# A change to a kernel

A Trainium2 kernel in Tile. Each change is traced through the code before it is run; then its result is given, and at the end why.

## The inputs

From the reference program:

~~~python
D_MODEL = 1024
BATCH = 1
SEQ = 1024
DEPTH = 2
DEC_BATCH = 8
DEC_SEQ = 8
PAST_LEN = 512
PAGE_SIZE = 128
N_META = 16
N_A_LAYERS = DEPTH // 2
N_B_LAYERS = DEPTH - N_A_LAYERS
H_A = 8
DK_A = D_MODEL // (2 * H_A)
DV_A = D_MODEL // H_A
CHUNK_A = 64
GATE_CAP = 15.0
H_B = 16
DH_B = D_MODEL // H_B
Q_BLOCK = 128
D_FF = -(-8 * D_MODEL // (3 * 256)) * 256
EPS = 1e-6
kernel_name = 'fox_mlstm_yoco_step'
_drawn_inputs = setup_inputs
def setup_inputs(seed: int = 0) -> dict:
    key = jax.random.key(seed)
    ks = jax.random.split(key, 32)
    f32 = jnp.float32
    n_pages = PAST_LEN // PAGE_SIZE
    n_phys = (DEC_BATCH * n_pages * 5) // 4
    HK, HV, HD = H_A * DK_A, H_A * DV_A, H_B * DH_B
    def nrm(k, shape, scale=1.0):
        return jax.random.normal(k, shape, f32) * scale
    def gain(k, shape):
        return 1.0 + 0.05 * jax.random.normal(k, shape, f32)
    page_table = jax.random.permutation(ks[8], n_phys)[:DEC_BATCH * n_pages].reshape(DEC_BATCH, n_pages).astype(jnp.int32)
    return {
        'x_prompt': nrm(ks[0], (BATCH, SEQ, D_MODEL)),
        'x_sample': nrm(ks[1], (DEC_BATCH, DEC_SEQ, D_MODEL)),
        'state_C': nrm(ks[2], (N_A_LAYERS, DEC_BATCH, H_A, DK_A, DV_A), 0.5),
        'state_n': nrm(ks[3], (N_A_LAYERS, DEC_BATCH, H_A, DK_A), 0.5),
        'state_m': nrm(ks[4], (N_A_LAYERS, DEC_BATCH, H_A)),
        'cache_k': nrm(ks[5], (n_phys, PAGE_SIZE, H_B, DH_B)),
        'cache_v': nrm(ks[6], (n_phys, PAGE_SIZE, H_B, DH_B)),
        'cache_logf': jax.nn.log_sigmoid(3.0 + nrm(ks[7], (n_phys, PAGE_SIZE, H_B))),
        'page_table': page_table,
        'meta_tokens': nrm(ks[9], (N_META, D_MODEL)),
        'norm_a': gain(ks[10], (N_A_LAYERS, D_MODEL)),
        'w_in_a': nrm(ks[11], (N_A_LAYERS, D_MODEL, 2 * HK + 2 * HV + 2 * H_A), D_MODEL ** -0.5),
        'b_ig_a': nrm(ks[12], (N_A_LAYERS, H_A), 0.5),
        'b_fg_a': 3.0 + nrm(ks[13], (N_A_LAYERS, H_A), 0.5),
        'mh_norm_a': gain(ks[14], (N_A_LAYERS, H_A, DV_A)),
        'w_out_a': nrm(ks[15], (N_A_LAYERS, HV, D_MODEL), HV ** -0.5),
        'norm_kv': gain(ks[16], (D_MODEL,)),
        'w_kvf': nrm(ks[17], (D_MODEL, 2 * HD + H_B), D_MODEL ** -0.5),
        'b_fg_b': 3.0 + nrm(ks[18], (H_B,), 0.5),
        'k_norm_b': gain(ks[19], (DH_B,)),
        'norm_b': gain(ks[20], (N_B_LAYERS, D_MODEL)),
        'w_qo_b': nrm(ks[21], (N_B_LAYERS, D_MODEL, HD + D_MODEL), D_MODEL ** -0.5),
        'q_norm_b': gain(ks[22], (N_B_LAYERS, DH_B)),
        'w_out_b': nrm(ks[23], (N_B_LAYERS, HD, D_MODEL), HD ** -0.5),
        'norm_ffn': gain(ks[24], (DEPTH, D_MODEL)),
        'w_gate_up': nrm(ks[25], (DEPTH, D_MODEL, 2 * D_FF), D_MODEL ** -0.5),
        'w_down': nrm(ks[26], (DEPTH, D_FF, D_MODEL), D_FF ** -0.5),
        'norm_final': gain(ks[27], (D_MODEL,)),
    }
def setup_inputs(seed=0):
    import zlib
    import numpy as np
    out = dict(_drawn_inputs(seed))
    spreads = {}
    factors = {'cache_logf': 2.945, 'norm_b': 8.0, 'q_norm_b': 8.0}
    for name, (base, spread) in spreads.items():
        noise = np.random.default_rng([zlib.crc32(name.encode()), seed]).standard_normal(out[name].shape)
        drawn = base * np.exp(spread * noise) if base else spread * noise
        out[name] = __import__('jax').numpy.asarray(drawn.astype(out[name].dtype))
    for name, factor in factors.items():
        out[name] = (out[name] * factor).astype(out[name].dtype)
    return out
~~~

## The kernel

This version passes the check below. Parts that the changes do not touch are left out, as marked.

~~~python
from contextlib import ExitStack
import concourse.bass as bass
import concourse.tile as tile
from concourse import mybir
from concourse.masks import make_identity
F32 = mybir.dt.float32
F32R = mybir.dt.float32r
I32 = mybir.dt.int32
AF = mybir.ActivationFunctionType
ALU = mybir.AluOpType
AX = mybir.AxisListType
PSUM = bass.MemoryType.PSUM
DRAM = bass.MemoryType.DRAM
P = 128
D = 1024
KT = D // P
NB, NQ = 8, 8
NS = NB * NQ
NM = 16
SEQ = 1024
T0 = NS + NM
T = T0 + SEQ
NP = NM + SEQ
TT = [(0, T0)] + [(T0 + P * i, T0 + P * (i + 1)) for i in range(SEQ // P)]
NT = len(TT)
GRP = [(0, 1, 2), (3, 4, 5), (6, 7, 8)]
TS = [(TT[g[0]][0], TT[g[-1]][1]) for g in GRP]
SL = max(b - a for a, b in TS)
HA, DK, DV = 8, 64, 128
HB, DH = 16, 64
DFF = 2816
NF = DFF // P
PAGE, NPG = 128, 4
PAST = PAGE * NPG
EPS = 1e-6
CAP = 15.0
NEG = -1.0e30
G_A, G_F, G_KV, G_B, G_FIN, G_MH = 0, 8, 24, 32, 40, 48
NG = 56
class Net:
    def __init__(self, ctx, tc, I, O):
        self.ctx, self.tc, self.nc, self.I, self.O = ctx, tc, tc.nc, I, O
        self.n = 0
    def pool(self, name, bufs=1, **kw):
# ... lines 45 to 47 left out
    def uid(self, s):
        self.n += 1
        return f"{s}_{self.n}"
    def mm3(self, ps, sh, sl, mh, ml, first, last):
        mm = self.nc.tensor.matmul
        mm(ps, sh, mh, start=first, stop=False)
        mm(ps, sh, ml, start=False, stop=False)
        mm(ps, sl, mh, start=False, stop=last)
    def consts(self):
        nc, I = self.nc, self.I
        c = self.ctx.enter_context(self.pool("const"))
        self.dram = self.ctx.enter_context(self.tc.tile_pool(name="scr", bufs=1, space=DRAM))
        self.c = c
        self.ident = c.tile([P, P], F32, name="ident")
# ... lines 62 to 67 left out
        self.cqP = c.tile([P, 8, HB], F32, name="cqP")
# ... lines 69 to 84 left out
    def load_w(self, pieces, g=None, nk=KT):
# ... lines 86 to 97 left out
        hi = self.wp.tile([P, nk, n], F32R, name=self.uid("whi"), tag="whi", bufs=self.wbufs[1])
        lo = self.wp.tile([P, nk, n], F32R, name=self.uid("wlo"), tag="wlo", bufs=self.wbufs[1])
        self.split(raw, hi, lo)
        return hi, lo
    def split(self, src, hi, lo):
        self.nc.scalar.copy(hi, src)
        self.nc.vector.tensor_tensor(out=lo, in0=src, in1=hi.bitcast(F32), op=ALU.subtract)
# ... lines 105 to 122 left out
        self.X[t] = tuple(
            self.xp.tile([P, KT, n], F32R, name=self.uid(f"x{t}{s}"), tag=f"x{t}{s}") for s in "hl"
        )
# ... lines 126 to 130 left out
        xh, xl = self.X[t]
        return xh[:, k, a:b], xl[:, k, a:b]
    def fm_cols(self, ps, wh, wl, t):
        xh, xl = self.X[t]
# ... lines 135 to 142 left out
        for i, (t0, t1) in enumerate(TT):
# ... lines 144 to 152 left out
        t0, t1 = TS[t]
# ... lines 154 to 163 left out
                s = sp.tile([P, SL], F32, name=self.uid("ns"), tag="ns")[:, :n]
# ... lines 165 to 168 left out
        ps = pp.tile([P, 512], F32, name=self.uid("nps"), tag="n", bufs=1)
# ... lines 170 to 182 left out
        xh, xl = self.new_x(t)
# ... lines 184 to 197 left out
        for t0, t1 in TS:
# ... lines 199 to 201 left out
        nc, tc, I, O, ctx = self.nc, self.tc, self.I, self.O, self.ctx
        self.consts()
        self.hD = self.dram.tile([P, KT, T], F32, name="hD")
        self.X = {}
# ... lines 206 to 251 left out
    nc, I = self.nc, self.I
# ... lines 253 to 255 left out
        for i, (t0, t1) in enumerate(TT):
# ... lines 257 to 290 left out
    nc, I, O = self.nc, self.I, self.O
# ... lines 292 to 341 left out
def cache_prep(self):
    nc, I = self.nc, self.I
# ... lines 344 to 346 left out
    with self.pool("cp") as sp, self.pool("cpp", space=PSUM) as pp:
# ... lines 348 to 354 left out
        cs = sp.tile([P, PAST], F32, name="cs")
        lt = sp.tile([P, PAST], F32, name="csl")
        on = sp.tile([P, PAST], F32, name="cso")
        ps = pp.tile([P, 512], F32, name="csps")
        for n in range(NPG):
            nc.tensor.transpose(ps[:, n * P : n * P + P], lp[:, n].rearrange("p b h -> p (b h)"), self.ident)
        nc.scalar.activation(lt, ps, AF.Copy, scale=-1.0)
# ... lines 362 to 367 left out
def recurrence(self, kp, v, gates, qkD):
    nc, I, O = self.nc, self.I, self.O
    tm, den, ssq = self.fin
    if True:
        bias = kp.tile([P, 16], F32, name="gbias")
        nc.scalar.dma_start(bias[:, :8], I["b_ig_a"][0].partition_broadcast(P))
        nc.scalar.dma_start(bias[:, 8:], I["b_fg_a"][0].partition_broadcast(P))
        m0 = kp.tile([HA, NB], F32, name="m0")
# ... lines 376 to 378 left out
        for j in range(4):
            for a in range(2):
                nc.gpsimd.affine_select(out=selP[:, j, a * 64 : a * 64 + 64], in_=selP[:, j, a * 64 : a * 64 + 64],
                                        compare_op=ALU.not_equal, fill=1.0, base=-(2 * j + a), pattern=[[0, 64]],
                                        channel_multiplier=1)
        selS = kp.tile([NS, 4, P], F32, name="selS")
        nc.gpsimd.memset(selS, 0.0)
        for j in range(4):
            for a in range(2):
                nc.gpsimd.affine_select(out=selS[:, j, a * 64 : a * 64 + 64], in_=selS[:, j, a * 64 : a * 64 + 64],
                                        compare_op=ALU.not_equal, fill=1.0, base=-((2 * j + a) * 8 + 7),
                                        pattern=[[0, 64]], channel_multiplier=1)
        cap = kp.tile([P, P], F32, name="cap")
        nc.gpsimd.memset(cap, 0.0)
        nc.gpsimd.affine_select(out=cap, in_=cap, compare_op=ALU.is_ge, fill=NEG, base=0, pattern=[[1, P]],
                                channel_multiplier=-1)
        cap0 = kp.tile([T0, T0], F32, name="cap0")
        nc.gpsimd.memset(cap0, 0.0)
        nc.gpsimd.affine_select(out=cap0, in_=cap0, compare_op=ALU.is_ge, fill=NEG, base=0, pattern=[[1, T0]],
                                channel_multiplier=-1)
        c4 = cap0[:, :NS].rearrange("p (b t) -> p b t", t=NQ)
        nc.gpsimd.affine_select(out=c4, in_=c4, compare_op=ALU.is_ge, fill=NEG, base=0, pattern=[[-8, 8], [0, 8]],
                                channel_multiplier=1)
        nc.gpsimd.affine_select(out=cap0[:, NS:], in_=cap0[:, NS:], compare_op=ALU.is_ge, fill=NEG, base=-NS,
                                pattern=[[0, NM]], channel_multiplier=1)
        bm = kp.tile([NS, NB], F32, name="bm")
        nc.gpsimd.memset(bm, 1.0)
        nc.gpsimd.affine_select(out=bm, in_=bm, compare_op=ALU.is_ge, fill=0.0, base=0, pattern=[[-8, 8]],
                                channel_multiplier=1)
        nc.gpsimd.affine_select(out=bm, in_=bm, compare_op=ALU.is_ge, fill=0.0, base=7, pattern=[[8, 8]],
                                channel_multiplier=-1)
# ... lines 410 to 413 left out
        with self.pool("rowsA") as rp, self.pool("rowsAp", bufs=2, space=PSUM) as pp:
# ... lines 415 to 421 left out
            for dst, src in ((li, gates[:, :, :8]), (lf, lf_)):
                for q in range(3):
                    ps = pp.tile([HA, 512], F32, name=self.uid("rps"), tag="r")
                    i0 = (0, 3, 6)[q]
                    base = TT[i0][0]
# ... lines 427 to 452 left out
            sm = lambda a: a[:, :NS].rearrange("p (c t) -> p c t", t=NQ)
# ... lines 454 to 500 left out
def chunk(self, i, rp, pp, kp, C, v, qkD, eD, wD, tm, mask, wcP, den, ssq, sp=None, wcS=None, bm=None):
    nc, I, O = self.nc, self.I, self.O
    t0, t1 = TT[i]
    L = t1 - t0
# ... lines 505 to 520 left out
        ps = pp.tile([P, 512], F32, name="n0p", tag="sps", bufs=2)
# ... lines 522 to 527 left out
    at = eb
# ... lines 529 to 558 left out
        ps = pp.tile([P, DV + 1], F32, name=f"cp{i}{j}", tag="cps")
# ... lines 560 to 570 left out
        ps = pp.tile([P, 2, DV + 1], F32, name=f"nps{i}{g}", tag="nps", bufs=3)
# ... lines 572 to 618 left out
        ps = pp.tile([P, P], F32, name="nnp", tag="cps")
# ... lines 620 to 626 left out
def norm_heads(self, t, v, rp):
# ... lines 628 to 637 left out
    nc.scalar.activation(f, f, AF.Sqrt, scale=1.0 / DV, bias=self.eps)
    nc.vector.reciprocal(f, f)
    nc.vector.tensor_tensor(out=f, in0=f, in1=rd, op=ALU.mult)
    for x, i in enumerate(GRP[t]):
        L = TT[i][1] - TT[i][0]
# ... lines 643 to 645 left out
def gate_heads(self, v, ogD):
    nc = self.nc
    with self.pool("gh", bufs=3) as gp, self.pool("ghp", bufs=3, space=PSUM) as pp:
        for t, grp in enumerate(GRP):
            yh, yl = self.new_x(t)
            g0, g1 = TS[t]
            n = g1 - g0
            for h in range(HA):
                og = gp.tile([P, SL], F32, name=self.uid("ogc"), tag="ogc", bufs=4)
# ... lines 655 to 665 left out
def ffn(self, H, l, after):
    nc, I = self.nc, self.I
    wg, wd = I["w_gate_up"][l], I["w_down"][l]
    CH = 2
    with self.pool(f"ffn{l}", bufs=2) as fp, self.pool(f"ffnp{l}", bufs=3, space=PSUM) as pp:
        acts = {}
        def gate_up(f):
            ah = fp.tile([P, T], F32R, name=f"ah{l}_{f}", tag="ah", bufs=4)
            al = fp.tile([P, T], F32R, name=f"al{l}_{f}", tag="al", bufs=4)
            ss = []
            for u in range(2):
                c0 = u * DFF + f * P
# ... lines 678 to 691 left out
        def down(c, after=None):
# ... lines 693 to 718 left out
def final(self, H, t, gr, sp, pp):
    nc, O = self.nc, self.O
    for i in GRP[t]:
        t0, t1 = TT[i]
        L = t1 - t0
        o = sp.tile([P, D], F32, name=self.uid("of"), tag="nq", bufs=2)
        ps = pp.tile([P, 2, 512], F32, name=self.uid("fin"), tag="n", bufs=1)
        r = sp.tile([P, 3], F32, name=self.uid("fr"), tag="fr", bufs=2)
        for g in range(2):
            for k in range(4):
                nc.tensor.transpose(ps[:L, g, k * P : k * P + P], H[:, 4 * g + k, t0:t1], self.ident)
        for g in range(2):
            nc.scalar.activation(o[:L, g * 512 : g * 512 + 512], ps[:L, g], AF.Square, accum_out=r[:L, g : g + 1])
        nc.vector.tensor_tensor(out=r[:L, 2:3], in0=r[:L, 0:1], in1=r[:L, 1:2], op=ALU.add)
        nc.scalar.activation(r[:L, 2:3], r[:L, 2:3], AF.Sqrt, scale=1.0 / D, bias=self.eps[:L])
        nc.vector.reciprocal(r[:L, 2:3], r[:L, 2:3])
        for g in range(2):
            gs = slice(g * 512, g * 512 + 512)
            nc.vector.scalar_tensor_tensor(out=o[:L, gs], in0=ps[:L, g], scalar=r[:L, 2:3], in1=gr[:L, gs],
                                           op0=ALU.mult, op1=ALU.mult)
        if i == 0:
            nc.sync.dma_start(O["y_sample"].rearrange("b t d -> (b t) d"), o[:NS])
        else:
            nc.sync.dma_start(O["y_prompt"][0, (i - 1) * P : i * P], o)
@_add(Net)
def phase_b(self, ys):
# ... lines 745 to 761 stand in the diff
            nc.gpsimd.dma_start(so[:, cs], t[:NS, 0, :])
            nc.gpsimd.dma_start(po[:NM, cs], t[NS:T0, 0, :])
            nc.gpsimd.dma_start(po[NM:, cs].rearrange("(i p) d -> p i d", p=P), t[:, 1:, :])
        flat = lambda a: a.rearrange("t h d -> t (h d)")
        for c in (3, 0, 1, 2):
            vs = fp.tile([P, NT, 256], F32, name=f"vst{c}", tag="vst", bufs=1)
            def evac(i, m, ps):
                nc.scalar.copy(vs[:m, i, :], ps[:m, :256])
                if c == 3:
                    nc.scalar.copy(lf[:m, i, :], ps[:m, 256:272])
# ... lines 772 to 783 stand in the diff
                ss = fp.tile([P, NT, 4], F32, name=self.uid("ss"), tag="ss")
                nc.gpsimd.memset(ss, 1.0)
                def evac(i, m, ps):
                    nc.scalar.copy(raw[:m, i, :], ps[:m, :256])
                    sq = fp.tile([P, 256], F32, name=self.uid("sqb"), tag="sqb")
                    nc.scalar.activation(sq[:m], ps[:m, :256], AF.Square)
                    nc.vector.tensor_reduce(out=ss[:m, i, :], in_=sq[:m].rearrange("p (h d) -> p h d", d=DH),
                                            op=ALU.add, axis=AX.X)
# ... lines 792 to 813 stand in the diff
    with ExitStack() as cw, self.pool("spp") as sp, self.pool("sp2", bufs=2) as s2, self.pool("gb", bufs=3) as fp, \
            self.pool("spps", bufs=2, space=PSUM) as pp:
        self.wpools(cw, 2, 3)
        self.attend_sample(sp, s2, pp, *self.sample_prep(sp), ys)
        for m in range(8):
            wh, wl = self.load_w([wqo[:, D + m * P : D + (m + 1) * P]], G_B)
            for t, (t0, t1) in enumerate(TS):
                ps = pp.tile([P, 512], F32, name=self.uid("bps"), tag="b", bufs=3)
                self.fm_cols(ps[:, : t1 - t0], wh, wl, t)
                s = fp.tile([P, SL], F32, name=self.uid("ogb"), tag="ogb")
                nc.scalar.activation(s[:, : t1 - t0], ps[:, : t1 - t0], AF.Sigmoid)
                nc.gpsimd.dma_start(self.og2D[m, :, t0:t1], s[:, : t1 - t0])
@_add(Net)
def forget(self, lf):
    nc, I, O = self.nc, self.I, self.O
    with self.pool("fg") as fp, self.pool("fgp", bufs=1, space=PSUM) as pp:
        bf = fp.tile([P, HB], F32, name="bf")
        nc.scalar.dma_start(bf, I["b_fg_b"].partition_broadcast(P))
        nc.vector.tensor_tensor(out=lf, in0=lf, in1=bf.unsqueeze(1).broadcast_to([P, NT, HB]), op=ALU.add)
        self.log_sigmoid(fp, lf, [P, NT, HB], "B")
        nc.gpsimd.dma_start(O["s_logf"].rearrange("b t h -> (b t) h"), lf[:NS, 0, :])
        nc.gpsimd.dma_start(self.lfD, lf[:NS, 0, :])
        nc.gpsimd.dma_start(O["p_logf"][0, :NM], lf[NS:T0, 0, :])
        nc.gpsimd.dma_start(O["p_logf"][0, NM:].rearrange("(i p) h -> p i h", p=P), lf[:, 1:, :])
        lt = fp.tile([HB, T], F32, name="ltB")
        for q in range(3):
            ps = pp.tile([HB, 512], F32, name=f"fgps{q}", tag="fg")
            g0, g1 = TS[q]
# ... lines 842 to 845 left out
        on = fp.tile([HB, NP], F32, name="onB")
# ... lines 847 to 850 left out
        ps = pp.tile([P, 8, HB], F32, name="fgcq", tag="fg")
# ... lines 852 to 855 left out
def softmax_rows(self, pool, s, n, mx, cq, tag, bufs=3):
    nc = self.nc
    L = s.shape[0]
    nb = pool.tile([P, 3], F32, name=self.uid("nb"), tag=f"nb{tag}", bufs=bufs)[:L]
    nc.vector.scalar_tensor_tensor(out=nb[:, 0:1], in0=mx, scalar=cq, in1=cq, op0=ALU.subtract, op1=ALU.subtract,
                                   reverse0=True)
    nc.scalar.activation(s[:, :n], s[:, :n], AF.Exp, bias=nb[:, 0:1], accum_out=nb[:, 1:2])
    nc.vector.reciprocal(nb[:, 2:3], nb[:, 1:2])
    nc.gpsimd.tensor_tensor(out=s[:, :n], in0=s[:, :n], in1=nb[:, 2:3].broadcast_to([L, n]), op=ALU.mult)
@_add(Net)
def sample_prep(self, sp):
    nc, I, O = self.nc, self.I, self.O
# ... lines 868 to 871 left out
    on = sp.tile([P, NQ], F32, name="cson")
# ... lines 873 to 880 left out
    cq = sp.tile([P, NB], F32, name="cqS")
# ... lines 882 to 891 left out
    return cq, ncn
@_add(Net)
def row_mask(self, tmp, out, n):
    nc = self.nc
    for h in range(P // n):
        x = tmp[:, h, :]
        nc.gpsimd.memset(x, 0.0)
        nc.gpsimd.affine_select(out=x, in_=x, compare_op=ALU.is_ge, fill=NEG, base=-n * h, pattern=[[-1, n]],
                                channel_multiplier=1)
        nc.gpsimd.affine_select(out=x, in_=x, compare_op=ALU.is_ge, fill=NEG, base=n * h + n - 1, pattern=[[0, n]],
                                channel_multiplier=-1)
    nc.vector.tensor_reduce(out=out, in_=tmp.rearrange("p h t -> p t h"), op=ALU.max, axis=AX.X)
@_add(Net)
def attend_sample(self, sp, s2, pp, cq, ncn, Y):
    nc, I, O = self.nc, self.I, self.O
    NK = PAST + NS
    dm = sp.tile([P, 4, DH], F32, name="dm")
    nc.gpsimd.memset(dm, 1.0)
    for c in range(4):
        x = dm[32 * c : 32 * c + 32]
        nc.gpsimd.affine_select(out=x, in_=x, compare_op=ALU.is_ge, fill=0.0, base=0, pattern=[[-8, 4], [0, DH]],
                                channel_multiplier=1)
        nc.gpsimd.affine_select(out=x, in_=x, compare_op=ALU.is_ge, fill=0.0, base=7, pattern=[[8, 4], [0, DH]],
# ... lines 915 to 929 stand in the diff
        for z in range(2):
            r = slice(z * 64, z * 64 + 64)
            for u in range(2):
                c = (2 * u + z) * NQ
                nc.vector.tensor_copy(Q[r, u::2, c : c + NQ], qt[r, u::2, bs])
        ps = pp.tile([P, PAST], F32, name=f"sps{b}", tag="s", bufs=1)
        vb = []
        for n in range(NPG):
            pg = self.pages[b * NPG + n]
            kp = s2.tile([P, D], F32, name=f"kp{b}{n}", tag="kp", bufs=3)
            nc.sync.dma_start(kp, I["cache_k"][bass.DynSlice(pg, 1)].rearrange("a p h d -> (a p) (h d)"))
            vp = s2.tile([P, D], F32, name=f"vp{b}{n}", tag="vp", bufs=5)
            nc.sync.dma_start(vp, I["cache_v"][bass.DynSlice(pg, 1)].rearrange("a p h d -> (a p) (h d)"))
            vb.append(vp)
            kT = s2.tile([P, 8, PAGE], F32, name=f"kT{b}{n}", tag="kT")
            for g in range(2):
                pk = pp.tile([P, 4, P], F32, name=f"ktp{b}{n}{g}", tag="kt")
                for j in range(4):
                    nc.tensor.transpose(pk[:, j, :], kp[:, (4 * g + j) * P : (4 * g + j + 1) * P], self.ident)
                (nc.scalar.copy if g else nc.vector.tensor_copy)(kT[:, 4 * g : 4 * g + 4, :], pk)
# ... lines 950 to 961 left out
        mx = s2.tile([P, 2], F32, name=f"mx{b}", tag="mx")
        nc.vector.tensor_tensor_reduce(out=s[:, :PAST], in0=ps, in1=nck, scale=1.0, scalar=NEG, op0=ALU.add,
                                       op1=ALU.max, accum_out=mx[:, 0:1])
        nc.vector.tensor_tensor_reduce(out=s[:, PAST:], in0=pn[:, :NS], in1=ncn[:, b, :], scale=1.0,
                                       scalar=mx[:, 0:1], op0=ALU.add, op1=ALU.max, accum_out=mx[:, 1:2])
        self.softmax_rows(s2, s, NK, mx[:, 1:2], cq[:, b : b + 1], "S", 2)
        pt = s2.tile([P, 5, P], F32, name=f"ptS{b}", tag="ptS", bufs=1)
        ps = pp.tile([P, 4, P], F32, name=f"ptp{b}", tag="kt")
        for n in range(NPG):
            nc.tensor.transpose(ps[:, n, :], s[:, n * P : n * P + P], self.ident)
        nc.vector.tensor_copy(pt[:, :4, :], ps)
        nc.tensor.transpose(pn[:NS, 64 : 64 + P], s[:, PAST:], self.ident)
        nc.vector.tensor_copy(pt[:NS, 4, :], pn[:NS, 64 : 64 + P])
        po = pp.tile([P, 512], F32, name=f"po{b}", tag="po", bufs=1)
        for n in range(NPG + 1):
            for c in range(4):
                src, m = (vb[n], P) if n < NPG else (vn, NS)
                nc.tensor.matmul(po[32 * c : 32 * c + 32, :256], pt[:m, n, 32 * c : 32 * c + 32],
                                 src[:, 256 * c : 256 * c + 256], start=(n == 0), stop=(n == NPG))
        od = s2.tile([P, 4, DH], F32, name=f"od{b}", tag="od", bufs=1)
        nc.vector.tensor_tensor(out=od, in0=po[:, :256].rearrange("p (x d) -> p x d", x=4), in1=dm, op=ALU.mult)
        o1 = s2.tile([P, DH], F32, name=f"o1{b}", tag="o1", bufs=1)
        nc.vector.tensor_reduce(out=o1, in_=od.rearrange("p x d -> p d x"), op=ALU.add, axis=AX.X)
        nc.tensor.transpose(po[:DH, 256 : 256 + P], o1, self.ident)
        ov = po[:DH, 256 : 256 + P].rearrange("d (j z q) -> d j z q", z=2, q=NQ)
# ... lines 987 to 993 stand in the diff
    for g in range(2):
        nm = sp.tile([P, NM], F32, name=f"nm{g}")
        cm = sp.tile([P, 1], F32, name=f"cm{g}")
        for h in range(8):
            hh = 8 * g + h
            nc.sync.dma_start(nm[h * NM : (h + 1) * NM], self.cD[hh, :NM].partition_broadcast(NM))
            nc.sync.dma_start(cm[h * NM : (h + 1) * NM], self.cD[hh, :NM].unsqueeze(1))
        nc.vector.tensor_tensor(out=nm, in0=nm, in1=m16, op=ALU.add)
        Q = sp.tile([P, 4, P], F32, name=f"qmt{g}", tag="qmt")
        nc.gpsimd.memset(Q, 0.0)
        for j in range(4):
            for z in range(2):
                r = slice(z * 64, z * 64 + 64)
                nc.vector.tensor_copy(Q[r, j, (2 * j + z) * NM : (2 * j + z + 1) * NM], qt[r, 4 * g + j, NS:])
        pn = pp.tile([P, 512], F32, name=f"mps{g}", tag="sn", bufs=1)
        for j in range(4):
            nc.tensor.matmul(pn[:, :NM], Q[:, j, :], kt[:, 4 * g + j, NS:], start=(j == 0), stop=(j == 3))
        s = s2.tile([P, NM], F32, name=f"sM{g}", tag="sM")
        mx = s2.tile([P, 2], F32, name=f"mxM{g}", tag="mx")
        nc.vector.tensor_tensor_reduce(out=s, in0=pn[:, :NM], in1=nm, scale=1.0, scalar=NEG, op0=ALU.add,
                                       op1=ALU.max, accum_out=mx[:, 0:1])
        self.softmax_rows(s2, s, NM, mx[:, 0:1], cm, "S", 2)
        nc.tensor.transpose(pn[:NM, 64 : 64 + P], s, self.ident)
        pt = s2.tile([NM, P], F32, name=f"ptM{g}", tag="ptM")
        nc.vector.tensor_copy(pt, pn[:NM, 64 : 64 + P])
        po = pp.tile([P, 4, 32], F32, name=f"pom{g}", tag="po", bufs=1)
        for j in range(4):
            nc.tensor.matmul(po[:, j, :], vm[:, (4 * g + j) * P : (4 * g + j + 1) * P], pt[:, j * 32 : j * 32 + 32],
                             start=True, stop=True)
        for z in range(2):
            r = slice(z * 64, z * 64 + 64)
# ... lines 1025 to 1038 stand in the diff
        nc.sync.dma_start(og0, self.og2D[:, :, :T0].rearrange("m p t -> p m t"))
        nc.vector.tensor_tensor(out=ys, in0=ys, in1=og0, op=ALU.mult)
# ... lines 1041 to 1146 stand in the diff
_OUTS = [("y_prompt", (1, 1024, 1024)), ("y_sample", (8, 8, 1024)), ("p_C", (1, 1, 8, 64, 128)),
         ("p_n", (1, 1, 8, 64)), ("p_m", (1, 1, 8)), ("p_k", (1, 1040, 16, 64)), ("p_v", (1, 1040, 16, 64)),
         ("p_logf", (1, 1040, 16)), ("s_C", (1, 8, 8, 64, 128)), ("s_n", (1, 8, 8, 64)), ("s_m", (1, 8, 8)),
         ("s_k", (8, 8, 16, 64)), ("s_v", (8, 8, 16, 64)), ("s_logf", (8, 8, 16))]
def body(tc, I, O):
    with ExitStack() as ctx:
        Net(ctx, tc, I, O).run()
def kernel(**inputs):
    import numpy as _np
    import concourse.bacc as _bacc
    from concourse import mybir as _mybir
    from concourse.bass_utils import run_bass_kernel_spmd as _run
    nc = _bacc.Bacc("TRN2", target_bir_lowering=False, num_devices=1)
    arrays, I, O = {}, {}, {}
    for name in _INS:
        a = _np.ascontiguousarray(inputs[name])
        arrays[f"in_{name}"] = a
        I[name] = nc.dram_tensor(f"in_{name}", a.shape, _mybir.dt.from_np(a.dtype), kind="ExternalInput").ap()
    for name, shape in _OUTS:
        O[name] = nc.dram_tensor(f"out_{name}", shape, F32, kind="ExternalOutput").ap()
    with tile.TileContext(nc) as tc:
        body(tc, I, O)
    r = _run(nc, [arrays], core_ids=[0])
    return tuple(r.results[0][f"out_{name}"] for name, _ in _OUTS)
~~~

## The check

Each version is built for the chip and then run in the instruction-level simulator with its race detector on. The run must end, and the outputs must be finite and agree with the reference within bounds. A version can fail by a data race, a semaphore race, a deadlock, NaN or inf, wrong values, a read of memory that it has not written, or a refusal by the build. The simulator fills memory that was never written with NaN and refuses most reads of bytes that still belong to an earlier tile. Tile gives a tile its slot at its first write; tiles of one tag take their slots in the order in which the code first writes them, while other ready work may be reordered; a deadlock over slots is found when the kernel is built.

## Change 1, to the kernel above

~~~diff
--- before.py
+++ after.py
@@ -745,17 +745,22 @@
     nc, I, O = self.nc, self.I, self.O
     wkv, wqo = I["w_kvf"], I["w_qo_b"][0]
     scr = lambda n, s: self.dram.tile(s, F32, name=n)
-    self.ktD, self.qtD, self.og2D = (scr(n, [8, P, T]) for n in ("ktD", "qtD", "og2D"))
-    self.vD = scr("vD", [P, NT, D])
-    self.vsD = scr("vsD", [NM, D])
+    self.kD, self.qD = ([scr(n + z, [8, P, NP]) for z in "hl"] for n in ("kD", "qD"))
+    self.kS, self.qS = (scr(n, [8, P, T0]) for n in ("kS", "qS"))
+    self.og2D = scr("og2D", [8, P, T])
+    self.vD = scr("vD", [NP, D])
+    self.vsD = scr("vsD", [NS, D])
     self.cD = scr("cD", [HB, NP])
     self.lfD = scr("lfD", [NS, HB])
     with ExitStack() as cw, self.pool("fb", bufs=2) as fp, self.pool("fbp", bufs=2, space=PSUM) as pp:
         self.wpools(cw, 3, 5)
-        gn = fp.tile([P, 2, DH], F32, name="gqk", bufs=1)
-        nc.scalar.dma_start(gn[:, 0, :], I["k_norm_b"].partition_broadcast(P))
-        nc.scalar.dma_start(gn[:, 1, :], I["q_norm_b"][0].partition_broadcast(P))
-        nc.vector.tensor_scalar_mul(gn[:, 1, :], gn[:, 1, :], DH ** -0.5)
+        gn = fp.tile([P, DH], F32, name="gk", bufs=1)
+        nc.scalar.dma_start(gn, I["k_norm_b"].partition_broadcast(P))
+        gc = fp.tile([P, 2], F32, name="gqk", bufs=1)
+        for z in range(2):
+            nc.scalar.dma_start(gc[z * DH : z * DH + DH, 0:1], I["k_norm_b"].unsqueeze(1))
+            nc.scalar.dma_start(gc[z * DH : z * DH + DH, 1:2], I["q_norm_b"][0].unsqueeze(1))
+        nc.vector.tensor_scalar_mul(gc[:, 1:2], gc[:, 1:2], DH ** -0.5)
         lf = fp.tile([P, NT, HB], F32, name="lfB", bufs=1)
         nc.gpsimd.memset(lf, 0.0)
         def out_rows(t, po, so, cs):
@@ -772,12 +777,12 @@
             self.tm_proj([wkv[:, D + 256 * c : D + 256 * c + (272 if c == 3 else 256)]], G_KV, pp, "b", 4, evac)
             cs = slice(256 * c, 256 * c + 256)
             out_rows(vs, flat(O["p_v"][0]), flat(O["s_v"].rearrange("b t h d -> (b t) h d")), cs)
-            nc.gpsimd.dma_start(self.vD[:T0, 0, cs], vs[:T0, 0, :])
-            nc.gpsimd.dma_start(self.vD[:, 1:, cs], vs[:, 1:, :])
-            nc.gpsimd.dma_start(self.vsD[:, cs], vs[NS:T0, 0, :])
+            nc.gpsimd.dma_start(self.vsD[:, cs], vs[:NS, 0, :])
+            nc.gpsimd.dma_start(self.vD[:NM, cs], vs[NS:T0, 0, :])
+            nc.gpsimd.dma_start(self.vD[NM:, cs].rearrange("(i p) d -> p i d", p=P), vs[:, 1:, :])
             if c == 3:
                 self.forget(lf)
-        for w, g, gi, dst in ((wkv, G_KV, 0, self.ktD), (wqo, G_B, 1, self.qtD)):
+        for w, g, gi, dst, dstS in ((wkv, G_KV, 0, self.kD, self.kS), (wqo, G_B, 1, self.qD, self.qS)):
             for c in range(4):
                 raw = fp.tile([P, NT, 256], F32, name=self.uid("raw"), tag="raw")
                 nc.gpsimd.memset(raw[NS:, 0, :], 0.0)
@@ -792,22 +797,35 @@
                 self.tm_proj([w[:, 256 * c : 256 * c + 256]], g, pp, "b", 4, evac)
                 nc.scalar.activation(ss, ss, AF.Sqrt, scale=1.0 / DH, bias=self.eps)
                 nc.vector.reciprocal(ss, ss)
+                gcol = gc[:, gi : gi + 1]
                 for q in range(3):
                     v4 = raw[:, 3 * q : 3 * q + 3, :].rearrange("p i (h d) -> p (i h) d", d=DH)
                     nc.vector.tensor_tensor(out=v4, in0=v4, in1=ss[:, 3 * q : 3 * q + 3, :].rearrange(
                         "p i h -> p (i h)").unsqueeze(2).broadcast_to([P, 12, DH]), op=ALU.mult)
-                    nc.gpsimd.tensor_tensor(out=v4, in0=v4, in1=gn[:, gi, :].unsqueeze(1).broadcast_to([P, 12, DH]),
-                                            op=ALU.mult)
                     for hp in range(2):
+                        f = 2 * c + hp
                         ps = pp.tile([P, 512], F32, name=self.uid("btp"), tag="bt")
                         g0, g1 = TS[q]
+                        n = g1 - g0
                         for i in GRP[q]:
                             t0, t1 = TT[i]
                             nc.tensor.transpose(ps[:, t0 - g0 : t1 - g0], raw[: t1 - t0, i, hp * P : hp * P + P],
                                                 self.ident[: t1 - t0, : t1 - t0])
-                        st = fp.tile([P, SL], F32, name=self.uid("bst"), tag="bst")
-                        nc.scalar.copy(st[:, : g1 - g0], ps[:, : g1 - g0])
-                        nc.gpsimd.dma_start(dst[2 * c + hp, :, g0:g1], st[:, : g1 - g0])
+                        hi = fp.tile([P, SL], F32R, name=self.uid("bhi"), tag="bhi")
+                        lo = fp.tile([P, SL], F32R, name=self.uid("blo"), tag="blo")
+                        nc.scalar.activation(hi[:, :n], ps[:, :n], AF.Copy, scale=gcol)
+                        nc.vector.scalar_tensor_tensor(out=lo[:, :n], in0=ps[:, :n], scalar=gcol,
+                                                       in1=hi[:, :n].bitcast(F32), op0=ALU.mult, op1=ALU.subtract)
+                        o = max(NS - g0, 0)
+                        for z, x in enumerate((hi, lo)):
+                            nc.gpsimd.dma_start(dst[z][f, :, g0 + o - NS : g1 - NS], x[:, o:n].bitcast(F32))
+                        if q == 0:
+                            st = fp.tile([P, T0], F32, name=self.uid("bst"), tag="bst")
+                            nc.vector.tensor_scalar(out=st, in0=ps[:, :T0], scalar1=gcol, scalar2=None, op0=ALU.mult)
+                            nc.gpsimd.dma_start(dstS[f], st)
+                    if gi == 0:
+                        nc.gpsimd.tensor_tensor(out=v4, in0=v4, in1=gn.unsqueeze(1).broadcast_to([P, 12, DH]),
+                                                op=ALU.mult)
                 if gi == 0:
                     out_rows(raw, flat(O["p_k"][0]), flat(O["s_k"].rearrange("b t h d -> (b t) h d")),
                              slice(256 * c, 256 * c + 256))
@@ -915,15 +933,15 @@
                                 channel_multiplier=-1)
     qt = sp.tile([P, 8, T0], F32, name="qtS")
     kt = sp.tile([P, 8, T0], F32, name="ktS")
-    for t, d in ((qt, self.qtD), (kt, self.ktD)):
-        nc.sync.dma_start(t, d[:, :, :T0].rearrange("m p t -> p m t"))
+    for t, d in ((qt, self.qS), (kt, self.kS)):
+        nc.sync.dma_start(t, d.rearrange("m p t -> p m t"))
     qb = []
     for z in range(2):
         q = sp.tile([P, 8, 32], F32, name=f"qb{z}")
         nc.gpsimd.memset(q, 0.0)
         qb.append(q)
     vn = sp.tile([NS, D], F32, name="vnS")
-    nc.sync.dma_start(vn, self.vD[:NS, 0, :])
+    nc.sync.dma_start(vn, self.vsD)
     for b in range(NB):
         bs = slice(b * NQ, (b + 1) * NQ)
         Q = qb[b % 2]
@@ -987,7 +1005,7 @@
         for z in range(2):
             nc.vector.tensor_copy(Y[z * 64 : z * 64 + 64, :, bs], ov[:, :, z, :])
     vm = sp.tile([NM, D], F32, name="vmS", tag="vnS")
-    nc.sync.dma_start(vm, self.vsD)
+    nc.sync.dma_start(vm, self.vD[:NM])
     m16 = sp.tile([P, NM], F32, name="m16")
     mi = sp.tile([P, P // NM, NM], F32, name="mi")
     self.row_mask(mi, m16, NM)
@@ -1025,14 +1043,23 @@
             nc.vector.tensor_copy(Y[r, 4 * g : 4 * g + 4, NS:T0], po[r, :, z * NM : z * NM + NM])
 KSPLIT = {1: (144,), 2: (272,), 3: (400,), 4: (272, 256), 5: (400, 256), 6: (400, 384), 7: (512, 400),
           8: (384, 384, 272)}
+QG = (0, 3, 1, 2)
+LEAD = 9
 @_add(Net)
 def attend_prompt(self, ys):
-    nc, I, O = self.nc, self.I, self.O
+    nc, tc = self.nc, self.tc
     with self.pool("ap", bufs=1) as sp, self.pool("ap2", bufs=2) as s2, self.pool("app", bufs=2, space=PSUM) as pp:
-        mask = sp.tile([P, P], F32, name="mneg")
-        nc.gpsimd.memset(mask, 0.0)
-        nc.gpsimd.affine_select(out=mask, in_=mask, compare_op=ALU.is_ge, fill=NEG, base=0, pattern=[[-1, P]],
-                                channel_multiplier=1)
+        mask = sp.tile([P, 2, P], F32R, name="mneg")
+        idr = sp.tile([P, 2, P], F32R, name="idr")
+        tmp = sp.tile([P, 2, P], F32, name="mtmp")
+        for dst, fill, op, sign in ((mask, NEG, ALU.is_ge, -1), (idr, 1.0, ALU.not_equal, -1)):
+            nc.gpsimd.memset(tmp, 0.0)
+            for a in range(2):
+                for h in range(2):
+                    x = tmp[a * 64 : a * 64 + 64, h, :]
+                    nc.gpsimd.affine_select(out=x, in_=x, compare_op=op, fill=fill, base=h * 64, pattern=[[sign, P]],
+                                            channel_multiplier=1)
+            nc.vector.tensor_copy(dst, tmp)
         for t in range(3):
             self.new_x(t)
         og0 = sp.tile([P, KT, T0], F32, name="og0")
@@ -1041,106 +1068,163 @@
         self.split(ys, self.X[0][0][:, :, :T0], self.X[0][1][:, :, :T0])
         heads = {}
         def load(hp):
-            par = []
-            for nm, d in (("k", self.ktD), ("q", self.qtD)):
-                t = s2.tile([P, NP], F32, name=f"{nm}r{hp}", tag="rawP", bufs=1)
-                nc.sync.dma_start(t, d[hp, :, NS:])
-                th = s2.tile([P, NP], F32R, name=f"{nm}h{hp}", tag=f"{nm}h")
-                tl = s2.tile([P, NP], F32R, name=f"{nm}l{hp}", tag=f"{nm}l")
-                self.split(t, th, tl)
-                par.append((th, tl))
+            kq = []
+            for nm, d in (("q", self.qD), ("k", self.kD)):
+                for z in range(2):
+                    t = s2.tile([P, NP], F32R, name=f"{nm}{z}_{hp}", tag=f"{nm}{z}")
+                    nc.sync.dma_start(t.bitcast(F32), d[z][hp])
+                    kq.append(t)
+            ncb = []
+            for z in range(2):
+                t = s2.tile([P, NP], F32, name=f"ncb{z}_{hp}", tag=f"ncb{z}")
+                nc.sync.dma_start(t, self.cD[2 * hp + z].partition_broadcast(P))
+                ncb.append(t)
             cs = slice(hp * P, hp * P + P)
             vr = s2.tile([P, 9, P], F32, name=f"vr{hp}", tag="vr")
-            nc.sync.dma_start(vr[:, 1:, :], self.vD[:, 1:, cs])
-            nc.sync.dma_start(vr[:NM, 0, :], self.vsD[:, cs])
+            nc.sync.dma_start(vr[:, :8, :], self.vD[: 8 * P, cs].rearrange("(j p) d -> p j d", p=P))
+            nc.sync.dma_start(vr[:NM, 8, :], self.vD[8 * P :, cs])
             og = s2.tile([P, SEQ], F32, name=f"og{hp}", tag="ogP")
             nc.sync.dma_start(og, self.og2D[hp, :, T0:])
-            bias = []
-            for z in range(2):
-                h = 2 * hp + z
-                ncb = s2.tile([P, NP], F32, name=f"ncb{h}", tag=f"ncb{z}", bufs=1)
-                nc.sync.dma_start(ncb, self.cD[h].partition_broadcast(P))
-                ncm = s2.tile([P, 8, P], F32, name=f"ncm{h}", tag=f"ncm{z}", bufs=1)
-                nc.gpsimd.tensor_tensor(out=ncm, in0=ncb[:, NM:].rearrange("p (i k) -> p i k", k=P),
-                                        in1=mask.unsqueeze(1).broadcast_to([P, 8, P]), op=ALU.add)
-                bias.append((ncb, ncm))
-            heads[hp] = (*par, vr, og, bias)
-        def scores(hp, g, z, u):
-            (kh, kl), (qh, ql), _, _, bias = heads[hp]
-            h = 2 * hp + z
-            r = slice(z * 64, z * 64 + 64)
-            ncb, ncm = bias[z]
-            qb = 2 * g + u + 1
-            nk = NM + P * qb
-            q0 = NM + P * (qb - 1)
-            s = s2.tile([P, NP], F32, name=f"s{h}_{qb}", tag="s", bufs=8)
-            mx = s2.tile([P, 5], F32, name=f"mx{h}_{qb}", tag="mx", bufs=4)
-            at = 0
-            nmx = 0
-            for n in KSPLIT[qb]:
-                ps = pp.tile([P, 512], F32, name=f"sp{h}_{qb}_{at}", tag="sp", bufs=3)
-                self.mm3(ps[:, :n], qh[r, q0 : q0 + P], ql[r, q0 : q0 + P], kh[r, at : at + n], kl[r, at : at + n],
-                         True, True)
-                for a, b in ([(0, n)] if at + n < nk else [(0, n - P), (n - P, n)]):
-                    nc.vector.tensor_tensor_reduce(
-                        out=s[:, at + a : at + b], in0=ps[:, a:b],
-                        in1=ncm[:, qb - 1, :] if at + b == nk else ncb[:, at + a : at + b], scale=1.0,
-                        scalar=NEG if nmx == 0 else mx[:, nmx - 1 : nmx],
-                        op0=ALU.add, op1=ALU.max, accum_out=mx[:, nmx : nmx + 1])
-                    nmx += 1
-                at += n
-            self.softmax_rows(s2, s, nk, mx[:, nmx - 1 : nmx], self.cqP[:, qb - 1, h : h + 1], "P", 4)
-            return s
-        groups = [(hp, g) for hp in range(8) for g in range(4)]
-        load(0)
-        ready = {}
-        for z in range(2):
+            heads[hp] = (kq, ncb, vr, og)
+        rows = {}
+        def scores(hp, g):
+            (qh, ql, kh, kl), ncb, _, _ = heads[hp]
+            sm = s2.tile([P, 2, 2], F32, name=f"sm{hp}_{g}", tag="sm", bufs=4)
+            ss = {}
+            rows[hp, g] = (ss, sm)
             for u in range(2):
-                ready[0, z, u] = scores(0, 0, z, u)
-        for n, (hp, g) in enumerate(groups):
-            _, _, vr, og, _ = heads[hp]
-            todo = []
-            if n + 1 < len(groups):
-                if groups[n + 1][0] != hp:
+                qb = 2 * g + u + 1
+                nk = NM + P * qb
+                qs = slice(NM + P * (qb - 1), NM + P * qb)
+                for z in range(2):
+                    ss[z, u] = s2.tile([P, nk], F32, name=f"s{hp}_{qb}_{z}", tag=f"s{qb}")
+                mx = s2.tile([P, 2, 4], F32, name=f"mx{hp}_{qb}", tag="mx", bufs=4)
+                at = 0
+                for c, n in enumerate(KSPLIT[qb]):
+                    ps = [pp.tile([P, 512], F32, name=f"sp{hp}_{qb}_{c}_{z}", tag=f"sp{z}", bufs=1) for z in range(2)]
+                    diag = at + n == nk
+                    for x, (a, b) in enumerate(((qh, kh), (qh, kl), (ql, kh))):
+                        for z in range(2):
+                            r = slice(z * 64, z * 64 + 64)
+                            nc.tensor.matmul(ps[z][:, :n], a[r, qs], b[r, at : at + n], start=(x == 0),
+                                             stop=(x == 2 and not diag))
+                    if diag:
+                        for x in range(2):
+                            for z in range(2):
+                                r = slice(z * 64, z * 64 + 64)
+                                nc.tensor.matmul(ps[z][:, n - P : n], idr[r, x], mask[r, x], start=False, stop=(x == 1))
+                    for z in range(2):
+                        nc.vector.tensor_tensor_reduce(
+                            out=ss[z, u][:, at : at + n], in0=ps[z][:, :n], in1=ncb[z][:, at : at + n], scale=1.0,
+                            scalar=NEG if c == 0 else mx[:, z, c - 1 : c], op0=ALU.add, op1=ALU.max,
+                            accum_out=mx[:, z, c : c + 1])
+                    at += n
+                    if diag:
+                        nb = s2.tile([P, 2], F32, name=f"nb{hp}_{qb}", tag="nb", bufs=4)
+                        cq = self.cqP[:, qb - 1, 2 * hp : 2 * hp + 2]
+                        nc.gpsimd.tensor_tensor(out=nb, in0=cq, in1=mx[:, :, c], op=ALU.subtract)
+                        nc.gpsimd.tensor_tensor(out=nb, in0=nb, in1=cq, op=ALU.subtract)
+                        for z in range(2):
+                            nc.scalar.activation(ss[z, u], ss[z, u], AF.Exp, bias=nb[:, z : z + 1],
+                                                 accum_out=sm[:, u, z : z + 1])
+                    yield
+        def units(hp, g):
+            _, _, vr, og = heads[hp]
+            ss, sm = rows[hp, g]
+            po = pp.tile([P, 512], F32, name=f"op{hp}_{g}", tag="op")
+            nf = 2 * g + 1
+            out = []
+            for j0 in range(0, nf, 2):
+                tail = j0 + 1 == nf
+                hold = {}
+                def turn(j0=j0, tail=tail, hold=hold):
+                    pt = pp.tile([P, 2, 2, 256], F32, name=f"tp{hp}_{g}_{j0}", tag="tp")
+                    th = s2.tile([P, 2, 2, 256], F32, name=f"th{hp}_{g}_{j0}", tag="th", bufs=3)
+                    hold["th"] = th
+                    for x in range(1 if tail else 2):
+                        for z in range(2):
+                            for u in range(2):
+                                nc.tensor.transpose(pt[:, x, z, u * P : u * P + P],
+                                                    ss[z, u][:, (j0 + x) * P : (j0 + x + 1) * P], self.ident)
+                    if not tail:
+                        nc.scalar.copy(th, pt)
+                        return
+                    for z in range(2):
+                        nc.tensor.transpose(pt[:, 1, 0, z * P : z * P + P], ss[z, 1][:, nf * P : (nf + 1) * P],
+                                            self.ident)
+                    for z in range(2):
+                        for u in range(2):
+                            nc.tensor.transpose(pt[:NM, 1, 1, (2 * z + u) * 32 : (2 * z + u) * 32 + 32],
+                                                ss[z, u][96:, (nf + u) * P : (nf + u) * P + NM],
+                                                self.ident[96:, 96:])
+                    f = lambda a: a.rearrange("p x z q -> p (x z q)")
+                    nc.scalar.copy(f(th)[:, :768], f(pt)[:, :768])
+                    nc.vector.tensor_copy(th[:NM, 1, 1, :P], pt[:NM, 1, 1, :P])
+                def prod(j0=j0, tail=tail, hold=hold):
+                    th = hold["th"]
+                    mm = nc.tensor.matmul
+                    ds = [slice(z * 64, z * 64 + 64) for z in range(2)]
+                    for x in range(1 if tail else 2):
+                        for z in range(2):
+                            mm(po[ds[z], :256], vr[:, j0 + x, ds[z]], th[:, x, z], start=(j0 + x == 0), stop=False)
+                    if not tail:
+                        return
+                    for z in range(2):
+                        mm(po[ds[z], P:256], vr[:, nf, ds[z]], th[:, 1, 0, z * P : z * P + P], start=False, stop=False)
+                    for u in range(2):
+                        for z in range(2):
+                            c = (2 * z + u) * 32
+                            mm(po[ds[z], u * P + 96 : u * P + P], vr[:NM, nf + u, ds[z]], th[:NM, 1, 1, c : c + 32],
+                               start=False, stop=(u == 1))
+                    r = s2.tile([P, 2, 2], F32, name=f"r{hp}_{g}", tag="r")
+                    nc.vector.reciprocal(r, sm)
+                    for u in range(2):
+                        for z in range(2):
+                            mm(po[ds[z], 256 + u * P : 256 + u * P + P], r[:, u, z : z + 1].broadcast_to([P, DH]),
+                               self.ident, start=True, stop=True)
+                    y = s2.tile([P, 256], F32, name=f"y{hp}_{g}", tag="y")
+                    nc.vector.tensor_tensor(out=y, in0=po[:, :256], in1=og[:, 256 * g : 256 * g + 256], op=ALU.mult)
+                    nc.vector.tensor_tensor(out=y, in0=po[:, 256:], in1=y, op=ALU.mult)
+                    c0 = T0 + 256 * g
+                    for t, (t0, t1) in enumerate(TS):
+                        a, b = max(c0, t0), min(c0 + 256, t1)
+                        if a < b:
+                            xh, xl = self.X[t]
+                            xs = slice(a - t0, b - t0)
+                            ya = y[:, a - c0 : b - c0]
+                            nc.gpsimd.tensor_copy(xh[:, hp, xs], ya)
+                            nc.gpsimd.tensor_tensor(out=xl[:, hp, xs], in0=ya, in1=xh[:, hp, xs].bitcast(F32),
+                                                    op=ALU.subtract)
+                out.append((turn, prod))
+            return out
+        groups = [(hp, g) for hp in range(8) for g in QG]
+        nu = sum(g + 1 for _, g in groups)
+        ns = sum(len(KSPLIT[2 * g + 1]) + len(KSPLIT[2 * g + 2]) for _, g in groups)
+        def pieces():
+            for hp, g in groups:
+                yield from scores(hp, g)
+        with tc.manual_schedule(engines={mybir.EngineType.PE}):
+            load(0)
+            todo = pieces()
+            made = done = 0
+            late = None
+            for hp, g in groups:
+                if g == QG[0] and hp < 7:
                     load(hp + 1)
-                todo = [(z, u) for u in range(2) for z in range(2)]
-            ss = {(z, u): ready.pop((n, z, u)) for z in range(2) for u in range(2)}
-            po = pp.tile([P, 256], F32, name=f"op{hp}_{g}", tag="op", bufs=2)
-            last = 2 * g + 2
-            ths = {}
-            def turn(kb):
-                k0, m = (0, NM) if kb == 0 else (NM + P * (kb - 1), P)
-                us = max(kb - (2 * g + 1), 0)
-                pt = pp.tile([P, 2, 256], F32, name=f"tp{hp}_{g}_{kb}", tag="tp", bufs=3)
-                for z in range(2):
-                    for u in range(us, 2):
-                        nc.tensor.transpose(pt[:m, z, u * P : u * P + P], ss[z, u][:, k0 : k0 + m], self.ident)
-                th = s2.tile([P, 2, 256], F32, name=f"th{hp}_{g}_{kb}", tag="th", bufs=4)
-                c = slice(us * P, 256)
-                (nc.vector.tensor_copy if kb % 5 == 4 else nc.scalar.copy)(th[:m, :, c], pt[:m, :, c])
-                ths[kb] = (th, m, c)
-            turn(0)
-            turn(1)
-            for kb in range(last + 1):
-                while todo and (4 - len(todo)) * (last + 1) <= 4 * kb:
-                    z, u = todo.pop(0)
-                    ready[n + 1, z, u] = scores(*groups[n + 1], z, u)
-                th, m, c = ths.pop(kb)
-                for z in range(2):
-                    d = slice(z * 64, z * 64 + 64)
-                    nc.tensor.matmul(po[d, c], vr[:m, kb, d], th[:m, z, c], start=(kb == 0), stop=(kb == last))
-                if kb + 2 <= last:
-                    turn(kb + 2)
-            for z, u in todo:
-                ready[n + 1, z, u] = scores(*groups[n + 1], z, u)
-            y = s2.tile([P, 256], F32, name=f"y{hp}_{g}", tag="y")
-            nc.vector.tensor_tensor(out=y, in0=po, in1=og[:, 256 * g : 256 * g + 256], op=ALU.mult)
-            c0 = T0 + 256 * g
-            for t, (t0, t1) in enumerate(TS):
-                a, b = max(c0, t0), min(c0 + 256, t1)
-                if a < b:
-                    xh, xl = self.X[t]
-                    self.split(y[:, a - c0 : b - c0], xh[:, hp, a - t0 : b - t0], xl[:, hp, a - t0 : b - t0])
+                first = True
+                us = None
+                for k in range(g + 1):
+                    while made < ns and made < LEAD + done * ns // nu:
+                        next(todo, None)
+                        made += 1
+                    if us is None:
+                        us = units(hp, g)
+                    us[k][0]()
+                    if late:
+                        late()
+                    late = us[k][1]
+                    done += 1
+            late()
 _INS = ["x_prompt", "x_sample", "state_C", "state_n", "state_m", "cache_k", "cache_v", "cache_logf", "page_table",
         "meta_tokens", "norm_a", "w_in_a", "b_ig_a", "b_fg_a", "mh_norm_a", "w_out_a", "norm_kv", "w_kvf", "b_fg_b",
         "k_norm_b", "norm_b", "w_qo_b", "q_norm_b", "w_out_b", "norm_ffn", "w_gate_up", "w_down", "norm_final"]
~~~

### Trace

**Step 1. The hunks.**
- 745: DRAM scratch becomes `kD`, `qD` (hi and lo, `[8,P,NP]`), `kS`, `qS`, `vD [NP,D]`, `vsD [NS,D]`. Gains become `gn [P,DH]` and `gc [P,2]`.
- 772: `vsD` holds sample rows; `vD` holds 16 meta rows, then prompt rows.
- 792: the gain moves behind the transpose. ScalarE writes `hi`, VectorE writes `lo` and `st` from the `bt` bank, GpSimd DMAs store them.
- 915, 987: sample loads are renamed.
- 1025: `QG`, `LEAD`, F32R `mask` and `idr` of shape `[P,2,P]`.
- 1041: `load` DMAs into F32R tiles; `scores` is a generator; `units`; PSUM tags `sp0`, `sp1`, `tp`, `op`; a manual PE schedule.

**Step 2. Scratch indices.** `TS` = (0,336), (336,720), (720,1104). For q=0, `o`=64: the target is 0:272, the source 64:336. For q=1, 272:656; for q=2, 656:1040. All `NP`=1040 columns are written. `kS` and `qS` take `ps[:, :T0]` at q=0 for all eight `f`. `vD[:NM]` and `vsD` match the new readers' shapes. `gc` repeats the 64 gains on both partition halves, as a head pair needs. `gn` is applied to `v4` after its transposes in trace order, so `p_k` carries the gain once.

**Step 3. Masks.** For `idr`, the value is p + 64h − j on a 64-partition slice, filled with 1 where it is zero. With p counted inside the slice, as the kernel's `dm` loop uses it, `idr[r,x]` selects rows 64x..64x+63 and `mask[r,x]` holds NEG where j > row. The two accumulated matmuls add the causal mask on the last 128 keys. Correct.

**Step 4. PSUM space.** `sp0` and `sp1` take one bank each. `tp` is 2·2·256·4 = 4096 B, two banks, times 2 bufs = 4. `op` takes 2. The total is 8 of 8.

**Step 5. SBUF growth.** Tags `s1`..`s8` hold Σ(16+128·qb) = 4736 floats, 18944 B, times 2 = 37888 B, against 8·4160 = 33280 before. `ncb` gains 8320 B and `th` 4096 B; `ncm` (8192 B) and `rawP` (4160 B) go. The net is about 7 KiB with the masks. The pools of `run` are not printed, so no total can be formed.

**Step 6. Does `units` find finished scores?** `nu` = 8·10 = 80. Pieces per group: g0 2, g3 6, g1 3, g2 5, so `ns` = 128 and the target is 9 + ⌊1.6·done⌋. At done=0, made=9 and g0 needs 2. At done=1, made=10 and g3 needs 8. At done=5, made=17 and g1 needs 11. At done=7, made=20 and g2 needs 16. Each head pair repeats this with +16, so every Exp is traced before its transposes. Scores of hp+1 start at piece 16(hp+1)+1, after `load(hp + 1)` was traced.

**Step 7. Slot cycles under the fixed PE order.** Each `s{qb}` tag has 2 slots, filled by z=0,1 of one head pair.
- (1,g0), pieces 17–18, come at done=5 and 6; the readers, turn of (0,g0), ran at done=0.
- (1,g3) starts at piece 19, done=7; the g3 turns ended at done=4.
- (1,g1) starts at piece 25, done=10; the turns ended at done=6.
- (1,g2) starts at piece 28, done=12; the turns ended at done=9.

`sm` has 4 slots: (1,g0) is written at done=5 and (0,g0) was read in the prod at done=1. `load(2)` at done=10 needs the `vr` and `og` slots of hp 0, freed by the late prod traced just after it. That prod needs only earlier work, so no cycle forms.

**Step 8. Key blocks.** Blocks now start at key 0. For g=0, nf=1: u=0 has 144 keys, block 0 plus 128:144; u=1 has 272 keys, blocks 0, 1 and 256:272. The 16 tail keys are visible only to queries with q+16 ≥ 128, inside rows 96:128. For g=3, u=1 the tail is 1024:1040 with `vr[:NM, 8]`. The copy `[:768]` and `th[:NM,1,1,:P]` read only written columns. Normalisation by `r` and the gate follow. Groups on `po` for z=0 and z=1 lie in different quadrants, and the `start=True` broadcasts come after the last accumulation and clear bits only. The values hold.

**Step 9. F32R operands.** `nc.sync.dma_start(t.bitcast(F32), d[z][hp])` is F32 to F32, so no cast is asked of HWDGE. Whether an F32R matmul may consume DMA-written bytes, the Trainium skill does not say; a refusal stays possible. The stride-0 stationary operand `r[...].broadcast_to([P, DH])` is likewise not covered.

**Step 10. Row tiles in `scores`.** z=0 uses partitions 0:64 and z=1 uses 64:128, different row tiles. Each writes its own tile `sp{z}`, a separate bank, and the mask matmuls keep the same pairing. Closed by `tag=f"sp{z}"`.

**Step 11. Row tiles in the tail turn.** `pt[:, 1]` is the second bank of `pt`, columns 512..1023. Two transposes with 128 contraction rows write `pt[:, 1, 0, ...]` there. Directly behind them come transposes of `ss[z, u][96:, ...]` with `self.ident[96:, 96:]`, a 32-row tile at row 96, writing `pt[:NM, 1, 1, ...]`: same bank, quadrant 0. Does anything separate them? Both are TensorE writes into one tile, which Tile gives queue order only, and no line adds a wait. The Trainium skill, "PSUM — Partial Sum Buffer", states that different row tiles may not access one bank at once and that software must synchronise them. Its measured case is row tiles of one tiling mode; here a full-height write is followed by a 32-row tile at another row position, so the match is close but not exact.

**Step 12. Row tiles in the tail prod.** The K=128 matmuls into `po[ds[z], P:256]` are followed by K=16 matmuls from `vr[:NM]` into the same bank. These start at row 0 and share row group 0; the passing code mixed 16 and 128 rows at row 0 too, but the closing fact is the shared start row, so they are not distinct positions. The weaker suspicion.

**Step 13. Weighing.** Indices, masks, slots and values close. Space and F32R legality cannot be decided from printed lines and would come first at build if they fail. The one printed fault is step 11: unsynchronised TensorE writes from row position 0 and row position 96 into one bank and quadrant, met on the first turn (hp 0, g 0, where j0=0 is the tail). The forecast is a PSUM bank conflict, with a build refusal second and a pass third.

Verdict before the run: it fails with a data race (chance of passing: 27 in 100).

### Result

The version passed the check. It also gave the right result on a Trainium2 chip.

## Why change 1 passed

A near version failed with a data race:

~~~text
PsumBankConflict: PSUM bank conflict (core 0): PE WRITE(sp0_1_0_0_18430) and the earlier PE WRITE(sp0_1_0_0_18430) both use PSUM bank 0, partitions 0-31, and nothing orders them: the earlier instruction is PE instruction #12157 and engine PE is only synchronized with PE instructions through #12102. PSUM collision: two Tensor Engine matmuls from different row tiles (stationary operands at SBUF partitions 0 and 64, tiling mode 64x128) write the same PSUM bank quadrant (partitions 0-127 and 0-127) without ordering. The PE array runs different row tiles of one tiling mode concurrently; on trn2 this is NRT error 1004 (PSUM_COLLISION) at 4 or more fp32 columns per matmul and silently wrong sums at [cut]
~~~

From that version to this one (the hunks that bear on the fault; one other is left out):

~~~diff
--- before.py
+++ after.py
@@ -1050,12 +1050,15 @@
     nc, tc = self.nc, self.tc
     with self.pool("ap", bufs=1) as sp, self.pool("ap2", bufs=2) as s2, self.pool("app", bufs=2, space=PSUM) as pp:
-        mask = sp.tile([P, P], F32R, name="mneg")
-        idr = sp.tile([P, P], F32R, name="idr")
-        m0 = sp.tile([P, P], F32, name="m0")
-        nc.gpsimd.memset(m0, 0.0)
-        nc.gpsimd.affine_select(out=m0, in_=m0, compare_op=ALU.is_ge, fill=NEG, base=0, pattern=[[-1, P]],
-                                channel_multiplier=1)
-        nc.vector.tensor_copy(mask, m0)
-        nc.vector.tensor_copy(idr, self.ident)
+        mask = sp.tile([P, 2, P], F32R, name="mneg")
+        idr = sp.tile([P, 2, P], F32R, name="idr")
+        tmp = sp.tile([P, 2, P], F32, name="mtmp")
+        for dst, fill, op, sign in ((mask, NEG, ALU.is_ge, -1), (idr, 1.0, ALU.not_equal, -1)):
+            nc.gpsimd.memset(tmp, 0.0)
+            for a in range(2):
+                for h in range(2):
+                    x = tmp[a * 64 : a * 64 + 64, h, :]
+                    nc.gpsimd.affine_select(out=x, in_=x, compare_op=op, fill=fill, base=h * 64, pattern=[[sign, P]],
+                                            channel_multiplier=1)
+            nc.vector.tensor_copy(dst, tmp)
         for t in range(3):
             self.new_x(t)
@@ -1109,6 +1112,6 @@
                         for x in range(2):
                             for z in range(2):
-                                r = slice((x ^ z) * 64, (x ^ z) * 64 + 64)
-                                nc.tensor.matmul(ps[z][:, n - P : n], idr[r], mask[r], start=False, stop=(x == 1))
+                                r = slice(z * 64, z * 64 + 64)
+                                nc.tensor.matmul(ps[z][:, n - P : n], idr[r, x], mask[r, x], start=False, stop=(x == 1))
                     for z in range(2):
                         nc.vector.tensor_tensor_reduce(
~~~

The easiest place to break was the causal mask added on TensorE in `scores`. The score matmuls put z=0 on partitions 0:64 and z=1 on 64:128, two row tiles, each with its own bank through `tag=f"sp{z}"`. The mask matmuls must keep that pairing, and `r = slice(z * 64, z * 64 + 64)` with `idr[r, x], mask[r, x]` does so. Both 64-row halves of the mask are stored on each partition half (`[P, 2, P]`, `base=h * 64`), so bank `sp{z}` is written by row tile z alone.

The near version used `slice((x ^ z) * 64, (x ^ z) * 64 + 64)`: at x=1, `ps[0]` was written from partition 64 after writes from partition 0. The message names that pair of positions: two writes of `sp0_1_0_0`, stationary operands at partitions 0 and 64, tiling mode 64x128. The later write is the x=1, z=0 mask matmul: in the printed lines it is the only write of `sp0_1_0_0` whose stationary operand starts at partition 64.

The rule comes from the message and from the Trainium skill, "PSUM — Partial Sum Buffer": row tiles of one tiling mode run concurrently and may not write one bank quadrant without ordering. The two agree. The present version also gave the right result on a chip.

The trace in hindsight. Step 11 went wrong. It says "here a full-height write is followed by a 32-row tile at another row position, so the match is close but not exact", and step 13 still ranked it as "the one printed fault". The assumption was that any two row positions in one bank collide. The measured rule, which step 11 itself cites, covers row tiles of one tiling mode. The printed shapes show different modes: `self.ident` with 128 rows, then `self.ident[96:, 96:]` with 32 rows. All four 32-row transposes share position 96, so no two row tiles of one mode meet in `pt[:, 1]`. Those lines stand in the passing version and raised no conflict; the chip result was right.

Step 12's suspicion falls the same way: `vr[:NM]` always starts at row 0. Step 10 closed the real risk correctly. Step 6 miscounted the pieces. By `KSPLIT`, g3 has 2 + 3 = 5 pieces and g2 has 2 + 2 = 4, not 6 and 5, so a head pair has 14 pieces, `ns` is 112 and the target is 9 + ⌊1.4·done⌋. At done=0, 1, 5 and 7 this gives made=9, 10, 16 and 18 against needs of 2, 7, 10 and 14, and the pattern repeats with +14, so the conclusion of step 6 holds.

Step 7 inherits the error in its piece numbers. (1,g0) is pieces 15–16, both at done=5; (1,g3) starts at piece 17, done=6; (1,g1) at piece 22, done=10; (1,g2) at piece 25, done=12. Each still comes after the turns that free its slots, so the conclusion of step 7 holds too. The other counts of steps 2 to 8 recount correctly.

To carry over. Where a change packs TensorE writes into 64-row or 32-row tiles, list for each PSUM tile the row position and tile height of every writer. The collision measured on trn2 needs two different row positions of one tiling mode in one bank quadrant with no wait between them.
